# A change to a kernel

A Trainium2 kernel in raw Bass. Each change is traced through the code before it is run; then its result is given, and at the end why.

## The inputs

From the reference program:

~~~python
D_MODEL = 1024
BATCH = 1
SEQ = 512
DEPTH = 1
CHUNK = 64
N_META = 16
D_MIX = D_MODEL
HEAD_DIM = 64
LRU_WIDTH = D_MIX // 4
LRU_HEADS = LRU_WIDTH // HEAD_DIM
CONV_A = 4
LRU_C = 8.0
FOX_WIDTH = D_MIX // 2
FOX_HEADS = FOX_WIDTH // HEAD_DIM
Q_BLOCK = 128
RWKV_WIDTH = D_MIX - LRU_WIDTH - FOX_WIDTH
RWKV_HEADS = RWKV_WIDTH // HEAD_DIM
W_RANK = 64
A_RANK = 64
G_RANK = 128
V_RANK = 32
GN_EPS = 64e-5
A_COLS = 2 * LRU_WIDTH
B_COLS = 3 * FOX_WIDTH + FOX_HEADS
C_COLS = 3 * RWKV_WIDTH + W_RANK + A_RANK + G_RANK
D_IN = A_COLS + B_COLS + C_COLS
C_SPLITS = (RWKV_WIDTH, 2 * RWKV_WIDTH, 3 * RWKV_WIDTH, 3 * RWKV_WIDTH + W_RANK, 3 * RWKV_WIDTH + W_RANK + A_RANK)
D_FF = 2816
CONV_F = 3
EPS = 1e-6
DEPTH_2 = 2
GRID_W = 64
CTX_LEN = 256
A_Q_HEADS = 8
A_KV_HEADS = 2
A_GROUP = A_Q_HEADS // A_KV_HEADS
A_WINDOW = 128
A_BLOCK = 128
B_HEADS = 4
NA_ROWS = 8
NA_COLS = 16
C_CHANNELS = 256
C_CONV_WIDTH = 31
A_Q_W = A_Q_HEADS * HEAD_DIM
A_KV_W = A_KV_HEADS * HEAD_DIM
def setup_inputs(seed=0):
    out = dict(first_inputs(seed))
    for name, value in second_inputs(seed + 1).items():
        if name != "x":
            out[name + "_2"] = value
    return out
def setup_inputs(seed=0):
    import zlib
    import numpy as np
    out = dict(_drawn_inputs(seed))
    spreads = {}
    factors = {'lru_gate_a_b': 29.652,
     'lru_gate_x_b': 8.0,
     'rwkv_w_up': 8.0,
     'rwkv_ln_b': 5.088,
     'ctx_2': 7.267,
     'c_ctx_2': 2.995,
     'b_mod_2': 8.0,
     'a_sink_2': 42.024,
     'nat_bias_2': 64.0,
     'conv_b_2': 8.0,
     'conv_ln_g_2': 22.104,
     'conv_ln_b_2': 53.144}
    for name, (base, spread) in spreads.items():
        noise = np.random.default_rng([zlib.crc32(name.encode()), seed]).standard_normal(out[name].shape)
        drawn = base * np.exp(spread * noise) if base else spread * noise
        out[name] = jnp.asarray(drawn.astype(out[name].dtype))
    for name, factor in factors.items():
        out[name] = (out[name] * factor).astype(out[name].dtype)
    return out
~~~

## The kernel

This version passes the check below. Parts that the changes do not touch are left out, as marked.

~~~python
import collections
from contextlib import ExitStack
import numpy as np
import concourse.bass as bass
from concourse import mybir
F32 = mybir.dt.float32
ALU = mybir.AluOpType
ACT = mybir.ActivationFunctionType
AX = mybir.AxisListType
P = 128
D = 1024
KD = D // P
SEQ = 512
N_META = 16
T1 = SEQ + N_META
HALF1 = T1 // 2
HD = 64
BANK = 512
NEG = -1e30
LRU_W = 256
# ... lines 21 to 26 left out
CH = 16
NCH = T1 // CH
CPT = P // CH
# ... lines 30 to 32 left out
CTX = 256
T2 = SEQ + CTX
NT2 = T2 // P
NTL = SEQ // P
LAYERS = 2
# ... lines 38 to 40 left out
N_EXP = 16
CAP_L = 2 * SEQ // N_EXP
CAP_C = 2 * CTX // N_EXP
# ... lines 44 to 47 left out
GRID_W = 64
GRID_H = SEQ // GRID_W
# ... lines 50 to 56 stand in the diff
    blocks = [(at, at + NEAR_W), (at + NEAR_W, at + 2 * NEAR_W)]
    return [(max(a, 0), min(b, GRID_W)) for a, b in blocks]
# ... lines 59 to 63 left out
    before = NEAR_KINDS[:NEAR_KINDS.index(i)]
    return sum(GRID_H * (b - a) for j in before for a, b in near_keys(j))
def constants():
    p = np.arange(P)
    f = np.float32
    parts = {}
# ... lines 70 to 82 left out
    parts["side"] = (p[:, None] // CH % 4 == np.arange(4)[None, :])
    parts["eye_head"] = (p[:, None] % HD == np.arange(HD)[None, :])
# ... lines 85 to 90 stand in the diff
                                    np.where(p[None, :] <= p[:, None], 0, -NEG)], 1)
    rot = np.zeros((P, P))
    for m in range(P):
        first = (m % 32) < 16
# ... lines 95 to 110 left out
    parts["near_mask"] = np.concatenate(masks, 1)
# ... lines 112 to 120 stand in the diff
            n += parts[name].shape[1]
        packed.append((np.ascontiguousarray(np.concatenate([np.asarray(parts[x], f) for x in names], 1)), at))
    return packed
CONSTS = constants()
# ... lines 125 to 134 left out
    at, n = {}, 0
    for name in names:
        at[name] = n
# ... lines 138 to 141 left out
N_IN, N_OUT, N_UP, N_DOWN = 12, 4, FT, FT // 2
N_MOD, N_IN2, N_OUT2 = 24, 8, 4
N_DELTA = 4
N_FIRST = N_DELTA + 8
# ... lines 146 to 149 left out
        self.sem, self.base = sem, 0
    def of(self, n):
        return self.base + n
    def close(self, n):
        self.base += n
class Steps:
    def __init__(self, eng, sem):
        self.eng, self.sem, self.n = eng, sem, 0
# ... lines 158 to 160 left out
    def free(self, ins):
        ins.then_inc(self.sem, 1)
        self.n += 1
    def join(self):
        self.eng.wait_ge(self.sem, self.n)
    def tell(self, sem):
        self.join()
        self.eng.sem_inc(sem, 1)
class Stream:
    def __init__(self, ring, loaded, chunks, slots):
        self.loaded, self.chunks, self.slots = loaded, chunks, slots
# ... lines 172 to 176 left out
        self.ahead, self.loads = [], None
        self.freed_by = {}
        self.before, self.turn = [], []
        last = {}
# ... lines 181 to 187 left out
    def lend(self, slot, ap, clear=None):
        self.home[slot] = ap
        if clear:
            self.clear[slot] = clear
    def slot(self, n):
        return self.home[self.slots[n]]
# ... lines 194 to 198 left out
        self.freed_by[n] = (sem, value)
# ... lines 200 to 202 left out
        self.ahead = []
# ... lines 204 to 218 left out
    out, at = [], 0
# ... lines 220 to 250 left out
        def _(dve):
            steps = k.steps(dve, "v")
            if beside:
                beside[0](dve, steps)
            for i in range(0, len(groups), 2):
                dve.wait_ge(ready.sem, ready.of(i + 1))
                finish(steps, free_v.sem, evacuate(k, "v", i, steps))
            dve.wait_ge(free_v.sem, free_v.of((len(groups) + 1) // 2))
        @block.scalar
        def _(act):
            steps = k.steps(act, "s")
            if beside:
                beside[1](act, steps)
            for i in range(1, len(groups), 2):
                act.wait_ge(ready.sem, ready.of(i + 1))
                finish(steps, free_s.sem, evacuate(k, "s", i, steps))
            if len(groups) > 1:
                act.wait_ge(free_s.sem, free_s.of(len(groups) // 2))
        @block.sync
        def _(sp):
            k.stream.issue(sp)
# ... lines 272 to 297 left out
class Modulation:
    BATCH = N_MOD // 2
# ... lines 300 to 302 left out
        self.chunks = [k.stream.take() for _ in range(LAYERS * N_MOD)]
# ... lines 304 to 308 left out
        first = 2 * (self.BATCH - 1 - j)
# ... lines 310 to 321 left out
        l, at = batch // 2, n * (batch % 2)
        dst = k.mod[:, l, at:at + n, :].rearrange("p (j b) w -> p j b w", b=2)
        src = bank[:, 2 * P:2 * P + 64].rearrange("p (b j w) -> p j b w", b=2, w=2)[:, 0:self.BATCH]
        add = k.b_mod[:, l, at:at + n].rearrange("p (j b) -> p j b", b=2).unsqueeze(3).to_broadcast([P, self.BATCH, 2, 2])
        return dve.tensor_tensor(dst, src, add, ALU.add)
PROB = 2 * T2
def attention(k, pairs, prob, before=None):
    nc = k.nc
    sg = k.sig
# ... lines 331 to 333 left out
    NB = len(prob)
    with ExitStack() as ctx:
        sb = k.alloc(ctx)
# ... lines 337 to 340 left out
        S = [k.psf[:, 2 * BANK * h:2 * BANK * (h + 1)] for h in range(2)]
# ... lines 342 to 474 left out
            def _(sp):
                k.stream.issue(sp)
# ... lines 477 to 484 left out
    ps = k.ps
# ... lines 486 to 488 left out
    const, const1, cols1 = tables
    order = [(NTL, N_META, 0)] + [(t, P, N_META + P * t) for t in range(NTL)]
# ... lines 491 to 493 left out
        sb = k.alloc(ctx)
# ... lines 495 to 508 left out
                        sp.dma_start(const[:, :], dram["const0"]).then_inc(gains_in.sem, 16)
# ... lines 510 to 513 left out
                sp.dma_start(const1, dram["const1"]).then_inc(tables_in.sem, 16)
# ... lines 515 to 559 left out
            def _(pe):
                pe.wait_ge(gains_in.sem, gains_in.of(32))
                for i, (t, n, at) in enumerate(order):
                    pe.wait_ge(normed.sem, normed.of(i + 1))
                    if i >= 4:
                        pe.wait_ge(taken_v.sem, taken_v.of(2 * (i - 3)))
                    for half in range(2):
                        for j in range(4):
                            at = (4 * half + j) * P
                            mm = pe.transpose(result(i, half)[:, j, :], token(i)[:, at:at + P], k.c("ident")[0:n, 0:n])
                        mm.then_inc(turned.sem, 1)
    for s in (squared, rooted, normed):
        s.close(N)
    for t, n, at in order:
# ... lines 574 to 581 left out
    stream, c1 = k.stream, k.c1
# ... lines 583 to 612 left out
    kap, bet, kti, rho, bend, kend, vv, G, bonusT = (mixed[:, i] for i in range(9))
    with ExitStack() as ctx:
        sb = k.alloc(ctx)
# ... lines 616 to 618 left out
        k.stream.ahead = [(hT[:, 0:KD - 1, :].rearrange("p k t -> p (k t)"), k.spill[:, SPILL_Q:SPILL_K + 3 * T1])]
# ... lines 620 to 628 left out
    nc, c1, c, stream = k.nc, k.c1, k.c, k.stream
    ps = k.ps
# ... lines 631 to 643 left out
    a, sg, kk, tmp, norm = t1[:, 0:2, :], t1[:, 2:4, :], t1[:, 4:6, :], bonusT, cum
# ... lines 645 to 649 left out
    at = 8 * T1
# ... lines 651 to 667 left out
        bank = 4 + 2 * (j % 2)
# ... lines 669 to 954 left out
        def _(sp):
            loads = sg_["load"]
            sp.dma_start(k.cond, k.dram["cond"]).then_inc(loads.sem, 16)
            sp.dma_start(k.b_mod[:, :, :], k.dram["b_mod"]).then_inc(loads.sem, 16)
            stream.issue(sp)
            sp.wait_ge(loads.sem, loads.of(32))
# ... lines 961 to 974 left out
def delta_tiles(k, sb, OT, kap, bet, kti, rho, bend, kend, vv, Wend, modulation, decay):
    nc, c = k.nc, k.c
    ps = k.ps
    H = RW_HEADS
    NT = NTL + 1
# ... lines 980 to 1125 left out
    S = len(lists[0])
    at = lambda t, s: S * t + s + 1
    shared = [(t, s) for t in range(NT) for s in range(S) if lists[t][s][2]]
    at_act = lambda t, s: sum(x <= (t, s) for x in shared)
    chunks = lambda t: range(CPT * t, CPT * t + ns[t] // CH) if 0 <= t < NT else ()
    slots = []
# ... lines 1132 to 1135 left out
    rows = sb("rows", [P, 2 * P])
    BATCH, BATCHES = modulation.BATCH, modulation.batches
# ... lines 1138 to 1255 left out
        def _(sp):
            for x in k.spilled:
                sp.wait_ge(x.sem, x.of(0))
            k.stream.issue(sp)
            sp.wait_ge(made.sem, made.of(at(NT - 1, S - 2)))
            sp.dma_start(decay, k.forget_rows.partition_broadcast(P)).then_inc(k.sig["load"].sem, 16)
# ... lines 1262 to 1274 left out
    nc, c, c1, ps = k.nc, k.c, k.c1, k.ps
# ... lines 1276 to 1278 left out
    made, moved, rooted, turned_over, spread, loads = (k.sig[n] for n in ("made", "moved", "rooted", "fine", "product", "load"))
# ... lines 1280 to 1305 left out
        def _(act):
            steps = k.steps(act, "s")
            steps(act.activation(eps[:, 1:2], k.one, ACT.Sqrt))
            act.wait_ge(moved.sem, moved.of(2))
            act.wait_ge(made.sem, made.of(3))
            act.activation(root[:, :], ps[:, SUMS, 0:HALF1], ACT.Sqrt, scale=1.0 / HD, bias=eps[:, 0:1]).then_inc(rooted.sem, 1)
# ... lines 1312 to 1329 left out
        def _(sp):
            k.stream.issue(sp)
            sp.wait_ge(loads.sem, loads.of(96))
# ... lines 1333 to 1346 left out
    place = places_of_tokens()
    def forbid(t):
        at, n = place[t]
# ... lines 1350 to 1355 left out
        at, n = place[t]
# ... lines 1357 to 1367 left out
        sb = k.alloc(ctx)
        attention(k, pairs, [sb("prob", [P, PROB])[:, :] for _ in range(3)])
def mix_out(k, sb, mixT, OT, hT):
    nc, c, c1, ps, psf, stream = k.nc, k.c, k.c1, k.ps, k.psf, k.stream
# ... lines 1372 to 1386 left out
    stream.ahead = [(row[:, :], k.dram["rows1"][0].partition_broadcast(P)), (y[:, 0:NTL, :], k.dram["x"]),
                    (y[0:SEEN, NTL, :], k.dram["meta"][N_META - SEEN:N_META])]
    chunks = [stream.take() for _ in range(N_OUT)]
# ... lines 1390 to 1517 left out
        def _(sp):
            stream.issue(sp)
# ... lines 1520 to 1533 left out
    nc, c, ps, psf, stream = k.nc, k.c, k.ps, k.psf, k.stream
    y, uT, mod = k.h1, by_channel_tile(k.tokens_a), k.mod[:, 0]
# ... lines 1536 to 1549 left out
    stream.ahead = [(y[:, NTL:NT2, :], k.dram["ctx"]), (row[:, :], k.dram["rows1"][1].partition_broadcast(P)),
                    (k.const2, k.dram["const2"]), (k.cols2, k.dram["cols2"].rearrange("l p c -> p l c"))]
    chunks = [stream.take() for _ in range(N_DOWN)]
# ... lines 1553 to 1697 left out
        def _(sp):
            stream.issue(sp)
# ... lines 1700 to 1776 left out
        def _(sp):
            k.stream.issue(sp)
# ... lines 1779 to 1784 left out
        sb = k.alloc(ctx)
        const2, cols2 = k.const2, k.cols2
        at = {n: (const2, v) for n, v in CONSTS[2][1].items()}
        first, k.at = k.c, at
# ... lines 1789 to 1801 left out
    nc, sg = k.nc, k.sig
# ... lines 1803 to 1805 left out
    products_, grow, gb = residual or (None, None, None)
    total, gb, placed = summed or (x, gb, None)
# ... lines 1808 to 1810 left out
    first = bool(residual or summed)
    shifted = sg["shifted"]
    u, uT, mod, base = to_next or (None, None, None, 0)
    with ExitStack() as ctx:
        sb = k.alloc(ctx)
# ... lines 1816 to 1867 left out
                def spread(which, t, signal):
                    steps.join()
                    steps(dve.bn_aggr(mv[:, which, t, :], stats[:, which, t, :, :]))
                    dve.tensor_scalar(rstd[:, which, t:t + 1], mv[:, which, t, 1:2], LN_EPS, None,
                                      ALU.add).then_inc(signal.sem, 1)
# ... lines 1873 to 1939 left out
                def _(pool):
                    for t in range(nt):
                        pool.wait_ge(normed.sem, normed.of(t + 1))
                        pool.dma_start(keep[P * t:P * t + P, :], u[:, t, :]).then_inc(sg["kept"].sem, 16)
            @block.sync
            def _(sp):
                k.stream.issue(sp)
                if store is not None:
                    for t in range(nt):
                        sp.wait_ge(normed.sem, normed.of(t + 1))
                        sp.dma_start(store(t), x[:, t, :]).then_inc(stored.sem, 16)
                    sp.wait_ge(stored.sem, stored.of(16 * nt))
# ... lines 1952 to 1966 left out
    nc, sg = k.nc, k.sig
    ready, totalled, meant, rooted, normed, stored, loads = (sg[n] for n in ("product", "squared", "meant", "rooted", "normed", "stored", "load"))
    with ExitStack() as ctx:
        sb = k.alloc(ctx)
# ... lines 1971 to 1976 left out
            def _(pe):
                for t in range(nt):
                    for half in range(2):
                        bank = k.ps[:, 2 * t + half, :]
                        pe.matmul(bank, k.c("ident"), total[:, t, half * BANK:(half + 1) * BANK], start=True, stop=False,
                                  skip_group_check=True)
                        mm = placed(pe, t, half, bank)
                    mm.then_inc(ready.sem, 1)
            @block.scalar
            def _(act):
                steps = k.steps(act, "s")
                steps(act.activation(eps[:, :], k.one, ACT.Identity, scale=LN_EPS))
                steps(act.activation(rstd[:, 0:1], eps[:, :], ACT.Sqrt))
                for t in range(nt):
                    r = rstd[:, t:t + 1]
                    act.wait_ge(ready.sem, ready.of(t + 1))
                    act.activation(x[:, t, :], sum_of(t), ACT.Identity, accum_out=mean[:, t:t + 1]).then_inc(totalled.sem, 1)
                    act.wait_ge(meant.sem, meant.of(t + 1))
                    steps(act.activation(x[:, t, :], sum_of(t), ACT.Square, bias=mean[:, t:t + 1], accum_out=r))
                    act.activation(r, r, ACT.Sqrt, scale=1.0 / D, bias=eps[:, :]).then_inc(rooted.sem, 1)
# ... lines 1997 to 2014 left out
            def _(sp):
                k.stream.issue(sp)
                for t in range(nt):
                    sp.wait_ge(normed.sem, normed.of(t + 1))
                    sp.dma_start(k.out[0, P * t:P * t + P, :], x[:, t, :]).then_inc(stored.sem, 16)
                sp.wait_ge(stored.sem, stored.of(16 * nt))
# ... lines 2021 to 2023 left out
def gate_rows(k, sb, l, mod, nw):
    nc, c = k.nc, k.c
    made, moved, loads = k.sig["made"], k.sig["moved"], k.sig["load"]
    gb = sb("gb", [P, 2, D])
# ... lines 2028 to 2030 left out
    with nc.Block() as block:
        @block.sync
        def _(sp):
            for i in range(2):
                sp.dma_start(gb[:, i, :], k.dram["rows2"][l, i].partition_broadcast(P)).then_inc(loads.sem, 16)
            k.stream.issue(sp)
            sp.wait_ge(loads.sem, loads.of(32))
        @block.vector
        def _(dve):
            steps = k.steps(dve, "v")
            for i, (w, c_) in enumerate(todo):
                if i >= 2:
                    dve.wait_ge(made.sem, made.of(i - 1))
                gate = mod[:, 2 * KD + c_:2 * KD + c_ + 4, w:w + 1].to_broadcast([P, 4, P])
                dve.tensor_tensor(diag[:, i % 2, :, :], c("ident").unsqueeze(1).to_broadcast([P, 4, P]), gate,
                                  ALU.mult).then_inc(moved.sem, 1)
            for i, (w, c_) in enumerate(todo):
                dve.wait_ge(made.sem, made.of(i + 1))
                steps.free(dve.tensor_copy(grow[:, w, c_ * P:(c_ + 4) * P], k.ps[:, i, :]))
            steps.join()
        @block.tensor
        def _(pe):
            for i in range(len(todo)):
                pe.wait_ge(moved.sem, moved.of(i + 1))
                pe.matmul(k.ps[:, i, :], c("ones"), diag[:, i % 2, :, :].rearrange("p a q -> p (a q)"), start=True,
                          stop=True).then_inc(made.sem, 1)
# ... lines 2057 to 2060 left out
def layer(k, l, x, mod, a, b):
    last = l == LAYERS - 1
    nq = SEQ if last else T2
    ntq = nq // P
    nw = 1 if last else 2
    mixT = by_channel_tile(a)
    u = by_token(b)
    with ExitStack() as outer:
        z = k.alloc(outer)("z", [P, 2, conv_width(nq)])
        with ExitStack() as inner:
            sbi = k.alloc(inner)
# ... lines 2072 to 2078 left out
            room = sbi("pad", [P, max(2 * n_pad, PROB)])
            pad = room[:, 0:2 * n_pad].rearrange("p (g t) -> p g t", g=2)
            NB = 4
# ... lines 2082 to 2098 left out
            if last:
                k.stream.lend(lent_slots(l)[0], x[:, NTL:NT2, :].rearrange("p t d -> p (t d)"))
            mixers(k, sbi, ntq, qa, ka, qb, kb, va, vb, mixT, bias, prob)
# ... lines 2102 to 2108 stand in the diff
    else:
        for i in range(3):
            k.stream.lend(lent[i], b[:, i * CHUNK:(i + 1) * CHUNK], (k.sig["kept"].sem, k.sig["kept"].of(0)))
# ... lines 2112 to 2123 stand in the diff
CONV_CTX = SEQ + CONV_GAP
def conv_width(nq):
# ... lines 2126 to 2128 left out
def project2(k, sb, uT, nq, qa, ka, qb, kb, va, vb, cin, pad, z, zt, raw, bias, vt, tmp):
    nc, c, c2, stream = k.nc, k.c, k.c2, k.stream
    ps, psf = k.ps, k.psf
# ... lines 2132 to 2135 left out
    NB, ntq = raw.shape[1], nq // P
# ... lines 2137 to 2321 left out
        def _(sp):
            stream.issue(sp)
# ... lines 2324 to 2335 left out
def near_keys_of(dst, src, r0, r1):
    half, x = NEAR_W // 2, on_grid(src)
    last = GRID_W // half - 1
# ... lines 2339 to 2342 left out
def mixers(k, sb, ntq, qa, ka, qb, kb, va, vb, mixT, bias, prob):
    c, c2 = k.c, k.c2
# ... lines 2345 to 2348 left out
    ctx = slice(SEQ, T2)
# ... lines 2350 to 2352 left out
    for t in range(ntq):
        if t < NTL:
            w0, w1 = max(0, t - 1), min(NTL - 1, t + 1)
            near = slice(P * w0, P * (t + 1))
            pieces, order = [near, ctx], list(range(w0, t + 1)) + [NTL, NTL + 1]
# ... lines 2358 to 2360 left out
            first = P * (1 - (t - w0))
        else:
            pieces, order, first = [ctx], [NTL, NTL + 1], P
# ... lines 2364 to 2394 left out
def project_out(k, mixT, z, ntq):
    chunks = [k.stream.take() for _ in range(N_OUT2)]
    ready = k.sig["product"]
    def products_(pe, t, half, bank):
# ... lines 2399 to 2405 left out
        for c_ in range(KD):
            w = k.stream.slot(pair[c_ // 4]).rearrange("p (k c) -> p k c", k=4)
            lhs = mixT[:, c_, P * t:P * t + P] if c_ < 6 else z[:, c_ - 6, conv_column(t):conv_column(t) + P]
            mm = pe.matmul(bank, lhs, w[:, c_ % 4, :], start=c_ == 0, stop=c_ == KD - 1)
# ... lines 2410 to 2417 stand in the diff
    C = int(ntq > NTL)
    PARTS = 1 + C
    G = C
    LEAD = 1 + G
    N_SC = 2 * NTL
    GB, UB, CG, CU, MISC = 0, 2, 4, 5, 6
# ... lines 2424 to 2427 left out
    LAST = PAIRS - 1
    gatL = sb("gatL", [P, NTL, 2, CAP_L])
    gtL = sb("gtL", [P, 1 if G else 2, NTL, P])
# ... lines 2431 to 2435 left out
    if C:
# ... lines 2437 to 2440 left out
        hidC = sb("hidC", [P, BANK])
        htC = sb("htC", [P, KD // 2, P])
# ... lines 2443 to 2468 stand in the diff
    begun, summed, latents_done = sg["begun"], sg["summed"], sg["latents_done"]
    targeted, weighed, ranked = sg["targeted"], sg["weighed"], sg["ranked"]
    nth = lambda n: 1 if n == 0 else 2 if n < LAST else 3
    chunks = [[stream.take() for _ in range(PAIR_CHUNKS)] for _ in range(PAIRS)]
    with nc.Block() as block:
        @block.tensor
        def _(pe):
# ... lines 2476 to 2490 left out
            def list_targets(n):
                if n == 0:
                    pe.wait_ge(indexed.sem, indexed.of(1))
                listing(n, HD, 4, lambda t: choL[:, t, 1, :], 0, NTL, 1)
                listing(n, P, 5, lambda t: choC[:, t, :, :, :].rearrange("p a h s -> p (a h s)"), NTL, 2, 3)
                listing(n, HD, 8, lambda t: choC[:, t, 1, :, :].rearrange("p h s -> p (h s)"), NTL, 2, 1).then_inc(targeted.sem, 1)
            def list_slots(n):
# ... lines 2498 to 2524 stand in the diff
                for ch in range(KD):
                    mm = pe.transpose(ps[:, CU, ch * HD:(ch + 1) * HD], rows[0:HD, 1, ch * P:(ch + 1) * P],
                                      c("ident")[0:HD, 0:HD])
                mm.then_inc(xs_turned.sem, 1)
            def gather(n):
                pe.wait_ge(choice.sem, choice.of(n + 1))
                for ch in range(KD):
                    for t in range(NTL):
                        mm = pe.matmul(psf[:, UB * BANK + ch * P:UB * BANK + (ch + 1) * P], u[:, t, ch * P:(ch + 1) * P],
                                       choL[:, t, :, :].rearrange("p a s -> p (a s)"), start=t == 0, stop=t == NTL - 1,
                                       skip_group_check=True)
                mm.then_inc(xs_turned.sem, 1)
            def matrix(n, m, bank, cbank, lhsL, lhsC, before_context=None):
# ... lines 2538 to 2554 left out
                for first in range(0, KD, group):
# ... lines 2556 to 2561 left out
                    for kk in range(first, first + group):
                        if C:
                            mm = context(kk)
# ... lines 2565 to 2573 stand in the diff
                    mm = pe.transpose(ps[:, MISC + 1, i * P:(i + 1) * P],
                                      gatC[:, i // 2, i % 2, :, :, :].rearrange("p a h s -> p (a h s)"), c("ident"))
                mm.then_inc(gtr.sem, 1)
            def turn_hidden(n, part):
                pe.wait_ge(hid.sem, hid.of(PARTS * n + part + 1))
                for c_ in range(KD if part == 0 else KD // 2):
                    bank = GB + c_ // 4 if part == 0 else CG
                    src = (hidL if part == 0 else hidC)[:, c_ * P:(c_ + 1) * P]
# ... lines 2582 to 2587 stand in the diff
                    t, half = i // 2, i % 2
                    pe.matmul(ps[:, MISC + half, :], gtL[:, n % 2, t, :], yeL[:, half * BANK:(half + 1) * BANK], start=True, stop=True,
# ... lines 2590 to 2596 left out
            for n in range(PAIRS):
# ... lines 2598 to 2603 left out
                        pe.wait_ge(xs_.sem, xs_.of(PARTS * (n + 2)))
                pe.wait_ge(xs_.sem, xs_.of(PARTS * (n + 1)))
# ... lines 2606 to 2611 stand in the diff
                    if n < LAST:
                        turn_latents(n + 1)
# ... lines 2614 to 2620 left out
                    matrix(n, 2, UB, CU, *ht, before_context=context_taken)
# ... lines 2622 to 2632 stand in the diff
                    if n < LAST:
                        pe.wait_ge(xs_.sem, xs_.of(n + 2))
                    matrix(n, 2, UB, CU, *ht)
        @block.vector
        def _(dve):
# ... lines 2638 to 2645 left out
            def choose(n):
                if G:
                    if n >= 1:
                        dve.wait_ge(targeted.sem, targeted.of(1))
                elif n >= 1:
                    dve.wait_ge(xs_turned.sem, xs_turned.of(PARTS * n))
                is_slot(choL[:, :, :, :], pos, n, 0, NTL, CAP_L)
# ... lines 2653 to 2661 stand in the diff
                    steps.join()
                for half in range(2 * C):
                    is_slot(gatC[:, :, half, :, half, :], pos, n, NTL, NT2, CAP_C)
                steps.join()
                times_gate(gatL[:, :, :, :], n, 0, NTL, CAP_L)
                for half in range(2 * C):
                    times_gate(gatC[:, :, half, :, half, :], n, NTL, NT2, CAP_C)
                steps.tell(gatd.sem)
            def take_sources(n):
# ... lines 2671 to 2674 left out
                got = ps[:, MISC + 1, :]
# ... lines 2676 to 2680 left out
                steps.tell(indexed.sem)
            def take_targets(n):
                if n == 0:
                    dve.wait_ge(targeted.sem, targeted.of(1))
                got = ps[:, MISC + 1, :]
                steps.free(dve.tensor_copy(index[0:HD, n, 2:3], got[0:HD, 4:5]))
                steps.free(dve.tensor_scalar(index[0:HD, n, 3:5], got[0:HD, 7:9], 2.0, c("low_half")[0:HD, :], ALU.mult, ALU.add))
                for par in range(2):
                    b = slice(HD * par, HD * par + HD)
                    steps.free(dve.tensor_copy(gates[b, n, 1:2], got[b, 5 + par:6 + par]))
# ... lines 2691 to 2705 stand in the diff
                steps.free(dve.tensor_copy(index[:, 1:LAST, 0], got[:, 0, :]))
                steps.free(dve.tensor_copy(gates[:, 1:LAST, :].rearrange("p n w -> p w n"), got[:, 1:4:2, :]))
                steps.free(dve.tensor_copy(index[0:HD, 1:LAST, 1:3].rearrange("p n a -> p a n"), got[0:HD, 2:5:2, :]))
                steps.tell(indexed.sem)
                steps.free(dve.tensor_scalar(index[0:HD, 1:LAST, 3:5].rearrange("p n a -> p a n"), got[0:HD, 5:7, :], 2.0,
                                             c("low_half")[0:HD, :], ALU.mult, ALU.add))
                steps.tell(weighed.sem)
            def modulate(n):
                dve.wait_ge(xs_turned.sem, xs_turned.of(PARTS * n + 1))
# ... lines 2715 to 2719 left out
            def ended(n):
# ... lines 2721 to 2735 left out
                else:
                    dve.wait_ge(used.sem, used.of(PAIR_CHUNKS * n + 24))
                    dve.tensor_tensor(yeL[:, :], yL, growL[:, :], ALU.mult).then_inc(yes.sem, 1)
            def add(n):
                for i in range(N_SC):
                    dve.wait_ge(scat.sem, scat.of(N_SC * n + i + 1))
                    y = moe[:, i // 2, (i % 2) * BANK:(i % 2 + 1) * BANK]
                    dve.tensor_tensor(y, y, ps[:, MISC + i % 2, :], ALU.add).then_inc(added.sem, 1)
# ... lines 2744 to 2746 left out
            choose(0)
# ... lines 2748 to 2763 stand in the diff
                    else:
                        dve.wait_ge(used.sem, used.of(PAIR_CHUNKS * n + 16))
# ... lines 2766 to 2780 left out
        def _(act):
            steps = k.steps(act, "s")
            def modulate(n):
                dst, m, part, bank = (xsC, HD, 1, CU) if G else (xsL, P, 0, UB)
                act.wait_ge(xs_turned.sem, xs_turned.of(PARTS * (n + 1)))
# ... lines 2786 to 2789 left out
                steps.tell(xs_.sem)
            modulate(0)
            for n in range(PAIRS):
                act.wait_ge(used.sem, used.of(PAIR_CHUNKS * n + 8))
# ... lines 2794 to 2801 stand in the diff
                    steps.tell(gts.sem)
                act.wait_ge(htr.sem, htr.of(PARTS * n + 1))
                act.copy(htL[:, :, :], psf[:, GB * BANK:(GB + 2) * BANK].rearrange("p (k s) -> p k s", k=KD)).then_inc(hts.sem, 1)
                if C:
                    act.wait_ge(htr.sem, htr.of(PARTS * n + 2))
                    act.copy(htC[:, :, :], ps[:, CG, :].rearrange("p (k s) -> p k s", k=4)).then_inc(hts.sem, 1)
# ... lines 2808 to 2814 stand in the diff
                def fetch(n):
                    pool.wait_ge(indexed.sem, indexed.of(nth(n)))
                    if n >= 1:
                        pool.wait_ge(xs_turned.sem, xs_turned.of(PARTS * n))
                    pool.indirect_dma_start(rows[:, 0, :], None, k.rows[:, :],
                                            bass.IndirectOffsetOnAxis(index[:, n, 0:1], 0)).then_inc(fetched.sem, 16)
                    pool.indirect_dma_start(rows[0:HD, 1, :], None, k.rows[:, :],
                                            bass.IndirectOffsetOnAxis(index[0:HD, n, 1:2], 0)).then_inc(fetched.sem, 16)
# ... lines 2823 to 2835 left out
                pool.wait_ge(sg["kept"].sem, sg["kept"].of(0))
                fetch(0)
                pool.dma_start(k.sums.rearrange("(t p) d -> p t d", p=P), moe[:, :, :]).then_inc(begun.sem, 16)
# ... lines 2839 to 2841 left out
                    sum_up(n - 1)
# ... lines 2843 to 2853 stand in the diff
        listed.close(1)
# ... lines 2855 to 2860 left out
        latents_done.close(2 * PAIRS)
# ... lines 2862 to 2875 stand in the diff
    ps = k.ps
    nx = sb("nx", [P, NT2])
    BOTH = 32 + N_EXP if ntq > NTL else N_EXP
# ... lines 2879 to 2999 left out
        def _(sp):
            k.stream.issue(sp)
# ... lines 3002 to 3007 left out
SIGNALS = ["product", "taken_v", "taken_s", "load", "squared", "rooted", "meant", "meant2", "rooted2", "shifted", "normed", "scores", "row_max", "exp", "probs",
# ... lines 3009 to 3012 left out
def lent_slots(l):
    at = RING + sum(LENT[:l])
    return list(range(at, at + LENT[l]))
def slot_order(count, whole, moe_at):
    turn = collections.deque(range(RING))
    slots = [n % (RING // 2) for n in range(whole)]
    length = N_EXP // 2 * PAIR_CHUNKS
    for n in range(whole, count):
        for l, at in enumerate(moe_at):
# ... lines 3022 to 3029 left out
    out, at = [], 0
# ... lines 3031 to 3034 left out
def program(nc, dram, out):
    k = Kernel()
    k.nc, k.dram, k.out = nc, dram, out
    with ExitStack() as ctx:
        k.ctx = ctx
        k.uid = 0
        def alloc(scope):
            def sb(name, shape, dt=F32):
                k.uid += 1
                return scope.enter_context(nc.sbuf_tensor(f"{name}_{k.uid}", shape, dt))
            return sb
        k.alloc = alloc
        sb = alloc(ctx)
        k.ps = ctx.enter_context(nc.psum_tensor("ps", [P, 8, BANK], F32))
        k.psf = k.ps[:, :, :].rearrange("p b c -> p (b c)")
        k.sig = {n: Signal(ctx.enter_context(nc.semaphore(n))) for n in SIGNALS}
        done = {w: Steps(None, ctx.enter_context(nc.semaphore("steps_" + w))) for w in ("v", "s", "g")}
        def steps(eng, who):
            done[who].eng = eng
            return done[who]
        k.steps = steps
# ... lines 3056 to 3058 left out
        chunks = w1[:N_FIRST] + wm + w1[N_FIRST:]
# ... lines 3060 to 3065 left out
        slots = slot_order(len(chunks), k.whole_ring, k.moe_at)
        k.stream = Stream(ring, loaded, chunks, slots)
        k.stream.limit = k.whole_ring
        k.stream.loads = k.sig["load"].sem
# ... lines 3070 to 3072 left out
        k.rows = nc.dram_tensor("token_rows", (T2, D), F32).ap()
# ... lines 3074 to 3077 left out
        k.mod = sb("mod", [P, LAYERS, 6 * KD, 2])
# ... lines 3079 to 3081 left out
        cond, const1, cols1, hT = parts_of(n_cond, n_const1, NP1, KD * T1)
        const2, cols2, tokens = parts_of(n_const2, LAYERS * NP2, NT2 * D)
        both = sb("both", [P, max(hT.stop, tokens.stop)])
        k.cond = both[:, cond].rearrange("p (k c) -> p k c", k=KD)
        const1, cols1 = both[:, const1], both[:, cols1]
        k.hT = both[:, hT].rearrange("p (k t) -> p k t", k=KD)
        k.const2, k.cols2 = both[:, const2], both[:, cols2].rearrange("p (l c) -> p l c", l=LAYERS)
        k.tokens_a = both[:, tokens]
        at = {**{n: (const, x) for n, x in CONSTS[0][1].items()}, **{n: (const1, x) for n, x in CONSTS[1][1].items()}}
# ... lines 3091 to 3120 left out
def lay_out(i):
# ... lines 3122 to 3124 left out
    first = 2 * LRU_W
# ... lines 3126 to 3145 left out
    cols1 = np.concatenate([cols[n] for n in COLS1], 1)
    sent = {"x": a["x"][0].reshape(NTL, P, D).transpose(1, 0, 2), "meta": a["meta_tokens"],
# ... lines 3148 to 3154 stand in the diff
        w_in2, w_out2 = a["w_in_2"][l], a["w_out_2"][l]
# ... lines 3156 to 3163 left out
        cols2.append(np.concatenate([cc[n] for n in COLS2], 1))
        rows2.append(np.stack([a[n][l] for n in ("ln1_g_2", "ln1_b_2", "ln2_g_2", "ln2_b_2")]))
# ... lines 3166 to 3173 left out
    sent.update(w2=np.concatenate(w2), w_mod=np.concatenate([column_chunks(w) for w in a["w_mod_2"]]), cols2=np.stack(cols2), rows2=np.stack(rows2), bias=bias,
                ctx=a["ctx_2"][0].reshape(2, P, D).transpose(1, 0, 2),
                w_exp=expert_chunks(a["w_gate_2"], a["w_up_2"], a["w_down_2"]))
    return {n: np.ascontiguousarray(v) for n, v in sent.items()}
def kernel(**inputs):
# ... lines 3179 to 3182 left out
    arrays, dram = {}, {}
    for name, a in sent.items():
        arrays["in_" + name] = a
        dram[name] = nc.dram_tensor("in_" + name, a.shape, mybir.dt.from_np(a.dtype), kind="ExternalInput").ap()
# ... lines 3187 to 3190 left out
~~~

## The check

Each version is built for the chip and then run in the instruction-level simulator with its race detector on. The run must end, and the outputs must be finite and agree with the reference within bounds. A version can fail by a data race, a semaphore race, a deadlock, NaN or inf, wrong values, a read of memory that it has not written, or a refusal by the build. The simulator fills memory that was never written with NaN and refuses most reads of bytes that still belong to an earlier tile.

## Change 1, to the kernel above

~~~diff
--- before.py
+++ after.py
@@ -50,7 +50,8 @@
 NA_COLS = 16
 NEAR_W = SEQ // NTL // GRID_H
 RING = 8
-LENT = (3, 7)
+LENT = (3, 10)
+N_OWN = 3
 CHUNK = 2048
 def near_keys(i):
     at = NEAR_W * i - NEAR_W // 2
@@ -85,6 +86,7 @@
     parts["scan_keep"] = np.broadcast_to(np.arange(T1) % CH != 0, (P, T1))
     first_only = len(parts)
     parts["iota"] = np.broadcast_to(np.arange(CAP_L), (P, CAP_L))
+    parts["order"] = np.broadcast_to(np.arange(SEQ), (P, SEQ))
     parts["token"] = p[:, None] + P * np.arange(NT2)[None, :]
     parts["low_half"] = (p[:, None] % HD) // CAP_C
     parts["band"] = np.concatenate([np.where(p[None, :] >= p[:, None], 0, -NEG), np.zeros((P, P + CTX)),
@@ -112,9 +114,10 @@
     both = ("ident", "ones", "fold")
     first = [n for i, n in enumerate(parts) if i < first_only and n not in both]
     second = ["iota", "token", "low_half", "band"]
-    inputs = [n for n in parts if n not in both and n not in first and n not in second]
+    last = ["order"]
+    inputs = [n for n in parts if n not in both and n not in first and n not in second and n not in last]
     packed = []
-    for names in (both, first, second, inputs):
+    for names in (both, first, second, inputs, last):
         at, n = {}, 0
         for name in names:
             at[name] = (n, parts[name].shape[1])
@@ -2102,7 +2105,7 @@
         with ExitStack() as inner:
             rows = gate_rows(k, k.alloc(inner), l, mod, nw)
             norm_tiles(k, ntq, x, residual=(project_out(k, mixT, z, ntq),) + rows, to_next=(u, mixT, mod, 3),
-                       keep=None if last else k.rows)
+                       keep=k.rows)
     lent = lent_slots(l)
     if last:
         k.stream.lend(lent[1], b[:, NTL * D:NT2 * D])
@@ -2112,12 +2115,14 @@
     moe = by_token(a)
     with ExitStack() as inner:
         sbi = k.alloc(inner)
-        gb = sbi("gb2", [P, 2, D])
-        k.stream.ahead = [(gb[:, i, :], k.dram["rows2"][l, 2 + i].partition_broadcast(P)) for i in range(2)]
+        gains = [k.dram["rows2"][l, 2 + i].partition_broadcast(P) for i in range(2)]
+        if not last:
+            gb = sbi("gb2", [P, 2, D])
+            k.stream.ahead = [(gb[:, i, :], gains[i]) for i in range(2)]
         with ExitStack() as scope:
-            placed = experts(k, k.alloc(scope), l, x, mod, ntq, moe, u, mixT)
+            placed, room = experts(k, k.alloc(scope), l, x, mod, ntq, moe, u, mixT, gains)
             if last:
-                last_norm(k, ntq, x, moe, gb, placed)
+                last_norm(k, ntq, x, moe, room, placed)
             else:
                 norm_tiles(k, ntq, x, summed=(moe, gb, placed), to_next=(moe, by_channel_tile(b), k.mod[:, l + 1], 0), back=k.back)
 CONV_GAP = CH_HALF
@@ -2410,8 +2415,8 @@
         return mm
     return products_
 PAIR_CHUNKS = 24
-def experts(k, sb, l, x, mod, ntq, moe, u, uT):
-    nc, c, c2 = k.nc, k.c, k.c2
+def experts(k, sb, l, x, mod, ntq, moe, u, uT, gains):
+    nc, c, c2, sg = k.nc, k.c, k.c2, k.sig
     ps, psf = k.ps, k.psf
     stream = k.stream
     PAIRS = N_EXP // 2
@@ -2443,26 +2448,34 @@
         yeC = sb("yeC", [P, BANK])
     growC = sb("growC", [P, BANK]) if C else None
     best = sb("best", [P, CAP_L])
-    keep = gatL[:, :, :, :].rearrange("p t a s -> p (t a s)")
-    if G:
-        found = sb("found", [P, CAP_L], mybir.dt.uint32)
+    keep = (gatL[:, :, :, :].rearrange("p t a s -> p (t a s)") if G else gtL[:, 1, :, :].rearrange("p t q -> p (t q)"))
+    found = sb("found", [P, CAP_L], mybir.dt.uint32)
+    if not G:
+        rows = sb("rows", [P, 1, D])
+        index = sb("index", [P, PAIRS, 1], mybir.dt.int32)
+        slots = sb("slots", [P, 2, PAIRS])
+        order = sb("order", [P, SEQ])
+        place = sb("place", [N_EXP, CAP_L])
+        stream.ahead = [(order[:, :], k.dram["const4"])]
+    else:
         place = gatC[:, :, :, :, :, :].rearrange("p a b c d s -> p (a b c d s)")[:, 0:CAP_L]
         rows = sb("rows", [P, 2, D])
         index = sb("index", [P, PAIRS, 5], mybir.dt.int32)
         gates = sb("gates", [P, PAIRS, 2])
         table = sb("table", [P, NT2, PAIRS, 3])
     if not C:
-        for i in range(2):
+        for i in range(N_OWN):
             stream.lend(lent_slots(l)[2 + i], sb("lent", [P, CHUNK])[:, :])
     with ExitStack() as ctx:
         route(k, k.alloc(ctx), (xsL[:, :, :, :].rearrange("p k a s -> p (k a s)"), htL[:, :, :].rearrange("p k s -> p (k s)"),
                                 rows[:, 0, :] if G else gtL[:, :, :, :].rearrange("p a t q -> p (a t q)"), hidL, yeL), uT, aff, pos, ntq, x, mod, moe, growL, growC,
               best, keep)
     if not C:
-        stream.lend(lent_slots(l)[4], moe[:, NTL:NT2, :].rearrange("p t d -> p (t d)"))
+        stream.lend(lent_slots(l)[2 + N_OWN], moe[:, NTL:NT2, :].rearrange("p t d -> p (t d)"))
         for i in range(2):
-            stream.lend(lent_slots(l)[5 + i], x[:, 2 * i:2 * i + 2, :].rearrange("p t d -> p (t d)"))
-    sg = k.sig
+            stream.lend(lent_slots(l)[3 + N_OWN + i], x[:, 2 * i:2 * i + 2, :].rearrange("p t d -> p (t d)"))
+            stream.lend(lent_slots(l)[5 + N_OWN + i], u[:, 2 * i:2 * i + 2, :].rearrange("p t d -> p (t d)"),
+                        (sg["xs_turned"].sem, sg["xs_turned"].of(1)))
     used, choice, listed, indexed, fetched = (sg[n] for n in ("used", "choice", "listed", "indexed", "fetched"))
     xs_turned, xs_, gatd, gtr, gts = (sg[n] for n in ("xs_turned", "xs", "gatd", "gtr", "gts"))
     silu, hid, htr, hts, yes, scat, added = (sg[n] for n in ("silu", "hid", "htr", "hts", "yes", "scat", "added"))
@@ -2498,27 +2511,33 @@
                 list_sources(n)
                 list_targets(n)
             def list_ranked():
-                pe.wait_ge(weighed.sem, weighed.of(1))
+                if G:
+                    pe.wait_ge(weighed.sem, weighed.of(1))
                 pe.wait_ge(ranked.sem, ranked.of(1))
                 first, second = slice(0, N_EXP), slice(32, 32 + N_EXP)
                 def spread(q, src, rows, slots, par, at):
                     return pe.matmul(ps[q:q + slots, MISC + 1, at * PAIRS:(at + 1) * PAIRS], src[rows, 0:slots],
                                      c("ident")[rows, rows.start + par:rows.stop:2], start=True, stop=True, skip_group_check=True)
+                for par in range(2):
+                    spread(HD * par, place, first, CAP_L, par, 0)
+                    mm = spread(HD * par, best, first, CAP_L, par, 1)
+                if not G:
+                    mm.then_inc(targeted.sem, 1)
+                    return
                 spread(0, place, first, CAP_L, 1, 4)
                 for par in range(2):
-                    spread(HD * par, place, first, CAP_L, par, 0)
-                    spread(HD * par, best, first, CAP_L, par, 1)
                     spread(CAP_C * par, place, second, CAP_C, par, 2)
                     for half in range(2):
                         spread(HD * par + CAP_C * half, best, second, CAP_C, par, 3)
                         mm = spread(CAP_C * half, place, second, CAP_C, par, 5 + par)
                 mm.then_inc(targeted.sem, 1)
             def turn_latents(n):
-                pe.wait_ge(fetched.sem, fetched.of(32 * (n + 1)))
-                if n >= 1:
+                pe.wait_ge(fetched.sem, fetched.of(32 * (n + 1) if G else 16 * n))
+                if n >= 1 and G:
                     pe.wait_ge(weighed.sem, weighed.of(nth(n)))
+                at = (MISC if G else UB) * BANK
                 for ch in range(KD):
-                    mm = pe.transpose(psf[:, MISC * BANK + ch * P:MISC * BANK + (ch + 1) * P], rows[:, 0, ch * P:(ch + 1) * P],
+                    mm = pe.transpose(psf[:, at + ch * P:at + (ch + 1) * P], rows[:, 0, ch * P:(ch + 1) * P],
                                       c("ident"))
                 mm.then_inc(xs_turned.sem, 1)
             def turn_context(n):
@@ -2565,9 +2584,7 @@
                         mm.then_inc(used.sem, 1)
                         stream.freed(chunks[n][8 * m + kk], used.sem, used.of(PAIR_CHUNKS * n + 8 * m + kk + 1))
             def turn_gates(n):
-                pe.wait_ge(gatd.sem, gatd.of(1 if G else n + 1))
-                if n >= 2 and not G:
-                    pe.wait_ge(added.sem, added.of(N_SC * (n - 1)))
+                pe.wait_ge(gatd.sem, gatd.of(1))
                 for t in range(NTL):
                     mm = pe.transpose(ps[:, MISC, t * P:(t + 1) * P], gatL[:, t, :, :].rearrange("p a s -> p (a s)"), c("ident"))
                 for i in range(4 * C):
@@ -2582,6 +2599,10 @@
                     mm = pe.transpose(ps[:, bank, (c_ % 4) * P:(c_ % 4 + 1) * P], src, c("ident"))
                 mm.then_inc(htr.sem, 1)
             def scatter(n):
+                if n >= 1:
+                    pe.wait_ge(gatd.sem, gatd.of(n + 1))
+                else:
+                    pe.wait_ge(gts.sem, gts.of(1))
                 for i in range(N_SC):
                     if n >= 1 or i >= 2:
                         pe.wait_ge(added.sem, added.of(N_SC * n + i - 1))
@@ -2606,6 +2627,8 @@
                 matrix(n, 0, GB, CG, *xs)
                 if G and n == 0:
                     list_targets(0)
+                elif n == 0:
+                    list_ranked()
                 pe.wait_ge(yes.sem, yes.of(PARTS * n))
                 matrix(n, 1, UB, CU, *xs, before_context=list_ranked if G and n == 0 else None)
                 if G:
@@ -2622,11 +2645,11 @@
                     if n + LEAD == LAST:
                         list_slots(LAST)
                 else:
-                    turn_gates(n)
+                    if n == 0:
+                        turn_gates(0)
                     turn_hidden(n, 0)
                     if n < LAST:
-                        gather(n + 1)
-                    pe.wait_ge(gts.sem, gts.of(n + 1))
+                        turn_latents(n + 1)
                     if n >= 1:
                         scatter(n - 1)
                     pe.wait_ge(hts.sem, hts.of(n + 1))
@@ -2653,9 +2676,11 @@
                 for half in range(2 * C):
                     is_slot(choC[:, :, :, half, :], pos, n, NTL, NT2, CAP_C)
                 steps.tell(choice.sem)
+            def place_gates(n):
+                steps.free(dve.tensor_scalar(gtL[:, n % 2, :, :].rearrange("p t q -> p (t q)"), order[:, :], slots[:, 0, n:n + 1],
+                                             slots[:, 1, n:n + 1], ALU.is_equal, ALU.mult))
+                steps.tell(gatd.sem)
             def gate(n):
-                if n >= 1 and not G:
-                    dve.wait_ge(gtr.sem, gtr.of(n))
                 is_slot(gatL[:, :, :, :], pos, n, 0, NTL, CAP_L)
                 if C:
                     steps.free(dve.memset(gatC[:, :, :, :, :, :], 0.0))
@@ -2691,15 +2716,23 @@
                 steps.tell(weighed.sem)
             def rank():
                 for i in range(CAP_L // 8):
-                    r = slice(0, 32 + N_EXP if i < CAP_C // 8 else N_EXP)
+                    r = slice(0, 32 + N_EXP if G and i < CAP_C // 8 else N_EXP)
                     top, w = best[r, 8 * i:8 * i + 8], keep[r, :]
                     steps.free(dve.max_index(found[r, 8 * i:8 * i + 8], top, w))
                     steps(dve.match_replace(w, top, w, -1.0))
-                steps.free(dve.tensor_copy(place[0:N_EXP, :], found[0:N_EXP, :]))
-                ctx = slice(32, 32 + N_EXP), slice(0, CAP_C)
-                steps(dve.tensor_copy(place[ctx], found[ctx]))
-                steps(dve.tensor_scalar(place[ctx], place[ctx], float(SEQ), None, ALU.add))
+                steps(dve.tensor_copy(place[0:N_EXP, :], found[0:N_EXP, :]))
+                if G:
+                    ctx = slice(32, 32 + N_EXP), slice(0, CAP_C)
+                    steps(dve.tensor_copy(place[ctx], found[ctx]))
+                    steps(dve.tensor_scalar(place[ctx], place[ctx], float(SEQ), None, ALU.add))
                 dve.sem_inc(ranked.sem, 1)
+            def take_slots():
+                dve.wait_ge(k.sig["load"].sem, k.sig["load"].of(16))
+                dve.wait_ge(targeted.sem, targeted.of(1))
+                got = ps[:, MISC + 1, 0:2 * PAIRS].rearrange("p (a n) -> p a n", n=PAIRS)
+                steps.free(dve.tensor_copy(slots[:, :, :], got))
+                steps.free(dve.tensor_copy(index[:, :, 0], got[:, 0, :]))
+                steps.tell(indexed.sem)
             def take_ranked():
                 dve.wait_ge(targeted.sem, targeted.of(2))
                 got = ps[:, MISC + 1, 0:7 * PAIRS].rearrange("p (a n) -> p a n", n=PAIRS)[:, :, 1:LAST]
@@ -2748,16 +2781,20 @@
             if G:
                 take_sources(0)
                 modulate(0)
+                rank()
                 take_targets(0)
+                take_ranked()
+            else:
+                gate(0)
                 rank()
-                take_ranked()
+                take_slots()
             for n in range(PAIRS):
-                if not G and n + LEAD < PAIRS:
-                    choose(n + LEAD)
-                elif G and n + LEAD == LAST:
+                if G and n + LEAD == LAST:
                     choose(LAST)
-                if not G or n == LAST:
+                if G and n == LAST:
                     gate(n)
+                elif not G and n >= 1:
+                    place_gates(n)
                 for part in range(PARTS):
                     if G and part == 0:
                         dve.wait_ge(latents_done.sem, latents_done.of(2 * n + 1))
@@ -2794,8 +2831,8 @@
                 act.activation(hidL[:, :], psf[:, GB * BANK:(GB + 2) * BANK], ACT.Silu).then_inc(silu.sem, 1)
                 if C:
                     act.activation(hidC[:, :], ps[:, CG, :], ACT.Silu).then_inc(silu.sem, 1)
-                if not G or n == LAST:
-                    act.wait_ge(gtr.sem, gtr.of(1 if G else n + 1))
+                if n == (LAST if G else 0):
+                    act.wait_ge(gtr.sem, gtr.of(1))
                     steps.free(act.copy(gtL[:, gate_place(n), :, :], ps[:, MISC, :].rearrange("p (t q) -> p t q", t=NTL)))
                     if C:
                         steps.free(act.copy(gtC[:, :, :, :], ps[:, MISC + 1, :].rearrange("p (t h q) -> p t h q", t=2, h=2)))
@@ -2808,7 +2845,7 @@
                 if n + 1 < PAIRS:
                     modulate(n + 1)
             act.wait_ge(xs_.sem, xs_.of(PARTS * PAIRS))
-            act.wait_ge(gts.sem, gts.of(1 if G else PAIRS))
+            act.wait_ge(gts.sem, gts.of(1))
         if G:
             @block.gpsimd
             def _(pool):
@@ -2843,11 +2880,27 @@
                 pool.wait_ge(summed.sem, summed.of(64 * LAST))
                 for t in range(NT2):
                     pool.dma_start(moe[:, t, :], k.sums[P * t:P * t + P, :]).then_inc(k.back[t].sem, 16)
+        if not G:
+            @block.gpsimd
+            def _(pool):
+                pool.wait_ge(sg["kept"].sem, sg["kept"].of(0))
+                pool.wait_ge(indexed.sem, indexed.of(1))
+                for n in range(1, PAIRS):
+                    if n >= 2:
+                        pool.wait_ge(xs_turned.sem, xs_turned.of(n))
+                    pool.indirect_dma_start(rows[:, 0, :], None, k.rows[:, :],
+                                            bass.IndirectOffsetOnAxis(index[:, n, 0:1], 0)).then_inc(fetched.sem, 16)
+        last = chunks[LAST][PAIR_CHUNKS // 2]
+        room = stream.slot(last).rearrange("p (i d) -> p i d", i=2)
         @block.sync
         def _(sp):
             stream.issue(sp)
+            if not C:
+                sp.wait_ge(*stream.freed_by[last])
+                for i in range(2):
+                    sp.dma_start(room[:, i, :], gains[i]).then_inc(k.sig["load"].sem, 16)
     used.close(PAIR_CHUNKS * PAIRS)
-    choice.close(2 if G else PAIRS)
+    choice.close(2 if G else 1)
     for s in (xs_turned, xs_, silu, hid, htr, hts, yes):
         s.close(PARTS * PAIRS)
     if G:
@@ -2862,14 +2915,19 @@
     else:
         scat.close(N_SC * LAST)
         added.close(N_SC * LAST)
-    for s in (gatd, gtr, gts):
-        s.close(1 if G else PAIRS)
+        for s in (indexed, targeted, ranked):
+            s.close(1)
+        fetched.close(16 * LAST)
+        k.sig["load"].close(16)
+    gatd.close(1 if G else PAIRS)
+    for s in (gtr, gts):
+        s.close(1)
     def placed(pe, t, half, bank):
         if t < NTL:
             return pe.matmul(bank, gtL[:, gate_place(LAST), t, :], yeL[:, half * BANK:(half + 1) * BANK], start=False, stop=True,
                              skip_group_check=True)
         return pe.matmul(bank, gtC[:, t - NTL, half, :], yeC[:, :], start=False, stop=True, skip_group_check=True)
-    return placed
+    return placed, room
 def route(k, sb, spare, uT, aff, pos, ntq, x, mod, moe, growL, growC, best, keep):
     nc, c, c2 = k.nc, k.c, k.c2
     made, moved, low = k.sig["made"], k.sig["moved"], k.sig["low"]
@@ -3148,7 +3206,7 @@
             "cond": np.pad(np.stack([by_channel(a["c_2"][0]), by_channel(a["c_ctx_2"])], 2), ((0, 0), (0, 0), (Modulation.WIDE - 32, 30))),
             "b_mod": np.stack([by_channel(b) for b in a["b_mod_2"]], 1),
             "w1": w1, "cols1": cols1, "rows1": np.concatenate([a["norm_mix_post"], a["norm_ffn_post"]]),
-            "const0": CONSTS[0][0], "const1": CONSTS[1][0], "const2": CONSTS[2][0], "const3": CONSTS[3][0]}
+            "const0": CONSTS[0][0], "const1": CONSTS[1][0], "const2": CONSTS[2][0], "const3": CONSTS[3][0], "const4": CONSTS[4][0]}
     order = np.arange(A_WIDTH).reshape(2, 4, HD).transpose(1, 0, 2).reshape(-1)
     w2, cols2, rows2 = [], [], []
     for l in range(LAYERS):
~~~

### Trace

**Step 1. Inventory.** "Last layer" means C = G = 0, PARTS = 1, PAIRS = 8, LAST = 7, N_SC = 8.
- Constants: LENT (3, 10), N_OWN = 3; `order` [128, 512] packed as a fifth group, `const4`.
- `layer`: `keep=k.rows` on both layers; `gb2` only when not last; `last_norm` takes `room`.
- `experts` buffers, last layer: `keep` moves to gtL[:, 1]; `found`, `rows` [P,1,D], `index`, `slots`, `order`, `place`; three own lent buffers; x and two halves of u lent.
- PE: `list_ranked` short form (MISC+1), `turn_latents` into UB, `turn_gates(0)` only, new waits in `scatter`.
- DVE: `place_gates`, `take_slots`, reordered prologue. ACT: gate copy once.
- Pool: indirect fetches for n = 1..7. SP: two gain DMAs into `room`.
- Closes: choice 1, gatd 8, gtr and gts 1, indexed, targeted and ranked 1, fetched 112, load 16. `const4` is sent.

**Step 2. Constants.** `order` is added after `first_only`, and is excluded from `inputs`, so const3 keeps its columns. CONSTS gets index 4, shape [128, 512], which equals the `order` tile. Closed by `for names in (both, first, second, inputs, last)`.

**Step 3. Does the load semaphore still count right?** `stream.ahead` carries one DMA (`order`), giving +16; `take_slots` waits `of(16)`. The two gains give +32, for 48 in all. `close(16)` leaves 32 above the new base, the amount the former two gain loads gave. Could the gains meet the first wait? They follow `sp.wait_ge(*stream.freed_by[last])`, a matmul of pair 7, which comes after `take_slots` through indexed and fetched. That is ordered.

**Step 4. keep in gtL[:, 1].** 4·128 = 512 columns, the size of `gatL` flattened (4·2·64). `gate(0)` writes gatL before `rank()`, so the move avoids destruction. `route` also receives all of gtL as spare; its lines are left out, so that overlap stays open. `place_gates(1)` overwrites gtL[:, 1] only after `rank()` on the same engine, with `steps(...)` between.

**Step 5. Pair 0 by hand.** PE gathers pair 0 (choice 1) and increments xs_turned to 1. ACT modulates and PE runs `matrix(0,0)`. Then `list_ranked` waits ranked 1. DVE has `gate(0)`, `rank()` and the ranked increment with no PE wait, then waits targeted 1. No cycle appears. The spreads write columns 0:16 of MISC+1 on partitions 0:64 and 64:128, each with start and stop true and no accumulation, so the cleared bits cost nothing. `take_slots` reads `0:2 * PAIRS` = 16 columns, exactly these.

**Step 6. Fetch and turn.** Pool waits indexed 1 and fetches n = 1 (fetched 16). `turn_latents(1)` waits `16 * n` = 16. Fetch 2 waits xs_turned 2, the increment from `turn_latents(1)`. Fetch 7 waits xs_turned 7, from `turn_latents(6)`; the total is 112 = 16·LAST. Each fetch waits for the preceding transpose, so two fetches are never in flight together. UB was read by DVE for the hidden product, and `turn_hidden` waits hid before the transposes overwrite UB.

**Step 7. Gates.** gatd rises to 1 at `gate(0)`, then one per `place_gates`, to 8. `scatter(0)` waits gts 1, `scatter(1)` gatd 2, `scatter(6)` gatd 7. For WAR on gtL[:, 0] at `place_gates(2)`: `scatter(0)` runs in PE trip 1, and `add(0)` waits all eight scat values; its call is in unprinted loop lines, but the forced alternation through added places it in DVE trip 1. MISC was released by ACT through gts; MISC+1 by `take_slots`, through indexed and fetched, before `scatter(0)`. `scalar` operands of `place_gates` are fp32 [P,1] columns, which VectorE allows.

**Step 8. G branch.** `rank()` before `take_targets(0)` uses no PE result. PE's `list_ranked` still waits weighed 1 and ranked 1. The weighed value comes from `take_targets(0)`, whose targeted 1 PE issued earlier. This closes too.

**Step 9. room.** Chunk 12 of pair 7 is moe chunk 180 of 192. If all 18 slots are rotating, eleven later chunks do not reuse its slot. Whether it falls on an x slot, which `last_norm` rewrites, depends on the unprinted part of `slot_order`. It is left undecided.

**Step 10. Who still reads u when it is lent?** The new lends are `stream.lend(lent_slots(l)[5 + N_OWN + i], u[...], (xs_turned.sem, xs_turned.of(1)))`. One reader is gather(0), closed by xs_turned 1. The second is new on this layer: `pool.dma_start(keep[...], u[:, t, :]).then_inc(sg["kept"].sem, 16)`, issued because keep is now k.rows. Its printed pool block ends with no wait for kept. Layer 0 guards this same hazard: `k.stream.lend(lent[i], b[...], (k.sig["kept"].sem, k.sig["kept"].of(0)))`. For the last layer the only printed kept wait is Pool's, before its fetches.

**Step 11. Is there an indirect order?** xs_turned 1 follows choice 1 and gather(0), none of which waits kept in printed lines. Pool's wait reaches PE only at `turn_latents(1)`, through fetched 16, so used 17 and above carry it, while used 1 to 16 do not. SP inherits that wait once it waits for pair 0 chunk 16 or later to be freed. With 18 slots, reuse of chunk 16 comes around chunk 34; the u slots presumably enter earlier in the rotation, guarded by xs_turned 1 and possibly used ≤ 16. The exact entry point is unprinted. The Trainium skill's DMA page says that nothing orders DMAs across the 16 engines and that the completion semaphore is the ordering available. If nothing else orders the two, a stream write into u[:, 0:2] or u[:, 2:4] could then overlap the save of u into k.rows.

**Step 12. Space.** About 6 KiB per partition is added for order, rows and small tiles, and 8 KiB for the third own buffer; gb2 returns 8 KiB. The total cannot be formed.

**Step 13. Weighing.** Counts, banks and waits of the new ranked path agree. The strongest suspicion is the lent u, whose clear names the PE read and not kept; if nothing else orders the kept DMA's read, it would be met early in the last layer's stream. The gtL spare overlap and the slot of room remain unproven. The forecast is a data race on u; a wait in an unprinted line or a late slot entry would make it pass.

Verdict before the run: it fails with a data race (chance of passing: 42 in 100).

### Result

The version passed the check. It also gave the right result on a Trainium2 chip.

## Why change 1 passed

A near version failed with a data race:

~~~text
PsumBankConflict: PSUM bank conflict (core 0): PE WRITE(ps) and the earlier DVE READ(ps) both use PSUM bank 7, partitions 0-31, and nothing orders them: the earlier instruction is DVE instruction #1339 and engine PE is only synchronized with DVE instructions through #1336.
Prior Instruction I-11368 : DVE TensorCopy out=[dt.float32@gates_109_set+1:[[16, 64], [1, 1]]] in=[dt.float32@ps_set+3589:[[4096, 64], [1, 1]]]  update:S[steps_v]++1
[cut]
~~~

From that version to this one:

~~~diff
--- before.py
+++ after.py
@@ -2512,4 +2512,6 @@
                 list_targets(n)
             def list_ranked():
+                if G:
+                    pe.wait_ge(weighed.sem, weighed.of(1))
                 pe.wait_ge(ranked.sem, ranked.of(1))
                 first, second = slice(0, N_EXP), slice(32, 32 + N_EXP)
@@ -2523,5 +2525,4 @@
                     mm.then_inc(targeted.sem, 1)
                     return
-                pe.wait_ge(weighed.sem, weighed.of(1))
                 spread(0, place, first, CAP_L, 1, 4)
                 for par in range(2):
~~~

The weak place is the G branch. DVE now runs `rank()` before `take_targets(0)`, so `ranked.of(1)` no longer implies that `take_targets(0)` has finished reading `ps[:, MISC + 1, :]`, which is bank 7. Before the change `rank()` came after `take_targets(0)`.

`list_ranked` writes that same bank with the `place` and `best` spreads, which now come first. What holds them back is `pe.wait_ge(weighed.sem, weighed.of(1))` under `if G:`, ahead of every spread.

The near version had that wait only after the first spreads. Its message names the DVE copy into `gates` from `ps` element 3589 = 7·512 + 5. That is `dve.tensor_copy(gates[b, n, 1:2], got[b, 5 + par:6 + par])` with `par` 0. PE was ordered only through #1336, likely the `tensor_scalar` on `place[ctx]` just before the `ranked` increment, three instructions before #1339: an index copy, an index `tensor_scalar`, then this copy.

The rule is in the message and in the Trainium skill's PSUM page: a TensorE write and a VectorE access may not meet in one bank and quadrant, whatever the columns. The last layer needs no such wait, because it has no `take_targets` and `take_slots` reads only after `targeted`. The near version on a chip: not run.

The trace in hindsight. Step 11 turned the forecast. It says the u slots "presumably enter earlier in the rotation", and step 13 ranked a race on that presumption. The printed lines show a clear on `xs_turned` and Pool's `kept` wait, but no load into u that precedes the ordered point. They gave a question to leave open, and the passing run reports no race there. Which line orders it is not pinned by the result.

Step 8 looked at the right place, but only for deadlock: "`rank()` before `take_targets(0)` uses no PE result." It never asked what the moved `rank()` stops proving. Comparing `dve.sem_inc(ranked.sem, 1)` with the later `got` reads in `take_targets`, and then with the spreads into `MISC + 1`, would have shown that `ranked` alone leaves bank 7 unguarded and that `weighed` is the line that closes it. Step 5 checked the bank's columns and the accumulation bits for the last layer only. The recounts in steps 3, 6 and 9 hold.

To carry over. When a producer is moved ahead of a PSUM reader on the same engine, its semaphore no longer covers that reader. Check that a later wait stands before the first matmul into that bank, in every branch that shares the code.
